# A change to a kernel

A Trainium2 kernel in Tile for eight cores. Each change is traced through the code before it is run; then its result is given, and at the end why.

## The inputs

From the reference program:

~~~python
D_MODEL = 1024
BATCH = 1
SEQ = 512
DEPTH = 2
N_A_LAYERS = DEPTH // 2
N_B_LAYERS = DEPTH - N_A_LAYERS
EPS = 1e-5
N_MOD = 9
D_FF = 2816
FFN_HALF = 0.5
SSM_EXPAND = 2
D_INNER = SSM_EXPAND * D_MODEL
SSM_HEADDIM = 64
SSM_HEADS = D_INNER // SSM_HEADDIM
SSM_GROUPS = 8
SSM_STATE = 128
CONV_WIDTH = 4
CHUNK = 128
CONV_DIM = D_INNER + 2 * SSM_GROUPS * SSM_STATE
IN_PROJ_DIM = D_INNER + CONV_DIM + SSM_HEADS
ATT_HEADS = 16
KV_HEADS = 4
HEAD_DIM = 64
WINDOW = 128
kernel_name = "yoco_mamba2_swa_sink_macaron_adaln"
~~~

The reference program's inputs, by name, type and shape, before any split over the cores:

~~~text
x: bfloat16 [1, 512, 1024]
c: bfloat16 [1, 1024]
ffn_norm_w: bfloat16 [2, 2, 1024]
ffn_w_gu: bfloat16 [2, 2, 1024, 5632]
ffn_w_down: bfloat16 [2, 2, 2816, 1024]
mod_w: bfloat16 [2, 1024, 9216]
mod_b: bfloat16 [2, 9216]
mix_norm_w: bfloat16 [2, 1024]
ssm_w_in: bfloat16 [1, 1024, 6176]
ssm_conv_w: bfloat16 [1, 4, 4096]
ssm_conv_b: bfloat16 [1, 4096]
ssm_dt_bias: bfloat16 [1, 32]
ssm_a_log: bfloat16 [1, 32]
ssm_d: bfloat16 [1, 32]
ssm_norm_w: bfloat16 [1, 2048]
ssm_w_out: bfloat16 [1, 2048, 1024]
kv_norm_w: bfloat16 [1024]
kv_mod_w: bfloat16 [1024, 2048]
kv_mod_b: bfloat16 [2048]
w_kv: bfloat16 [1024, 512]
b_kv: bfloat16 [512]
attn_w_q: bfloat16 [1, 1024, 1024]
attn_b_q: bfloat16 [1, 1024]
attn_sinks: bfloat16 [1, 16]
attn_w_o: bfloat16 [1, 1024, 1024]
attn_b_o: bfloat16 [1, 1024]
final_norm_w: bfloat16 [1024]
~~~

## The kernel

This version passes the check below.

~~~python
import einops
import numpy as np
from concourse import mybir
import concourse.bass as bass
from concourse.masks import make_identity
AF = mybir.ActivationFunctionType
OP = mybir.AluOpType
AX = mybir.AxisListType
BF = mybir.dt.bfloat16
HF = mybir.dt.float16
F32 = mybir.dt.float32
I32 = mybir.dt.int32
U16 = mybir.dt.uint16
ALL = ("core_a", "core_b", "hbm")
P = 128
EPS = 1e-5
DEPTH = 3
SEMS = 64
PW = 1000.0
XABUFS = 4
XA = 0.3
XB = 0.6
LN1, LN2 = 0.9406, -0.2518
YS = 1.0 / 256
NQ = 4
T = 128
def input_shard_spec():
    return {
        "c": (None, ALL),
        "mod_w": (None, ALL, None),
        "kv_mod_w": (ALL, None),
        "ffn_w_down": (None, None, ALL, None),
        "ssm_w_out": (None, ALL, None),
        "ssm_norm_w": (None, ALL),
        "ssm_dt_bias": (None, ALL),
        "ssm_a_log": (None, ALL),
        "ssm_d": (None, ALL),
        "attn_w_q": (None, None, ALL),
        "attn_b_q": (None, ALL),
        "attn_sinks": (None, ALL),
        "attn_w_o": (None, ALL, None),
    }
def kernel(tc, ins, outs):
    from contextlib import ExitStack
    with ExitStack() as es:
        _body(tc, ins, outs, es)
class Tl:
    def __init__(self, pool, shape, dt, name, psum=False, real=None, key=None):
        self.pool, self.shape, self.dt, self.name, self.psum, self.real = pool, shape, dt, name, psum, real
        row = np.empty([1] + list(shape[1:]), np.uint8)
        self.lo = row.__array_interface__["data"][0]
        self.arr = np.broadcast_to(row, shape)
        self.row = row
        self.acc = []
        self.ops = 0
        self.first = self.pe = None
        self.fin = 0.0
    def __getitem__(self, ix):
        return Vw(self, [("__getitem__", (ix,), {})], self.arr[ix], self.dt)
class Vw:
    def __init__(self, t, chain, arr, dt):
        self.t, self.chain, self.arr, self.dt = t, chain, arr, dt
    def _n(self, what, a, kw, arr, dt=None):
        return Vw(self.t, self.chain + [(what, a, kw)], arr, dt or self.dt)
    def __getitem__(self, ix):
        return self._n("__getitem__", (ix,), {}, self.arr[ix])
    def rearrange(self, pat, **kw):
        return self._n("rearrange", (pat,), kw, einops.rearrange(self.arr, pat, **kw))
    def unsqueeze(self, d):
        return self._n("unsqueeze", (d,), {}, np.expand_dims(self.arr, d))
    def to_broadcast(self, s):
        return self._n("to_broadcast", (s,), {}, np.broadcast_to(self.arr, s))
    def bitcast(self, dt):
        return self._n("bitcast", (dt,), {}, self.arr, dt)
    def span(self):
        a = self.arr
        if self.t.psum:
            return 0, self.t.row.size
        lo = a.__array_interface__["data"][0] - self.t.lo
        if lo < 0 or lo >= self.t.row.size:
            return 0, self.t.row.size
        return lo, lo + 1 + sum((n - 1) * s for n, s in zip(a.shape, a.strides))
    def real(self):
        r = self.t.real
        for what, a, kw in self.chain:
            r = getattr(r, what)(*a, **kw)
        return r
    def free(self):
        return int(np.prod(self.arr.shape[1:]))
def rl(x):
    return x.real() if isinstance(x, Vw) else x
class Op:
    __slots__ = ("eng", "dur", "fn", "pre", "suc", "left", "ready", "prio", "ix", "new", "tiles", "end", "vis", "res", "tab", "net", "start", "switch")
class Prog:
    SET = {AF.Silu: "S", AF.Exp: "E"}
    def __init__(self):
        self.ops = []
        self.prio = 0.0
        self.hold = ()
        self.pools = {}
        for e in ("tensor", "vector", "scalar", "gpsimd", "sync"):
            setattr(self, e, Eng(self, e))
    def tile(self, pool, shape, dt, name, bufs, psum=False):
        if name not in self.pools:
            self.pools[name] = [bufs, [(0.0, i) for i in range(bufs)],
                                [pool.tile(shape, dt, name=f"{name}_{i}") for i in range(bufs)]]
        t = Tl(pool, shape, dt, name, psum)
        t.key = name
        return t
    def add(self, eng, dur, fn, reads, writes, tab=None, net=None, after=()):
        o = Op()
        o.eng, o.dur, o.fn, o.tab, o.net = eng, dur, fn, tab, net
        o.prio, o.ix = self.prio, len(self.ops)
        o.pre, o.suc, o.new, o.tiles, o.res = {}, [], [], [], None
        acc = [(v, False) for v in reads] + [(v, True) for v in writes]
        for v, w in acc:
            lo, hi = v.span()
            for l2, h2, p, pw in v.t.acc:
                if (w or pw) and l2 < hi and lo < h2 and p is not o:
                    o.pre[p.ix] = p
        for v, w in acc:
            if not any(v.t is x for x in o.tiles):
                o.tiles.append(v.t)
                v.t.ops += 1
                if v.t.pool is not None:
                    if v.t.first is None:
                        v.t.first = o
                        o.new.append(v.t)
                    else:
                        o.pre[v.t.first.ix] = v.t.first
            lo, hi = v.span()
            if w:
                v.t.acc = [x for x in v.t.acc if not (lo <= x[0] and x[1] <= hi)]
            v.t.acc.append((lo, hi, o, w))
        for p in (*after, *self.hold):
            o.pre[p.ix] = p
        if eng == "tensor":
            t = writes[0].t
            if t.pe is not None:
                o.pre[t.pe.ix] = t.pe
            t.pe = o
        self.ops.append(o)
        return o
    def run(self, tc):
        ops = self.ops
        for o in ops:
            o.left = len(o.pre)
            o.ready = 0.0
            for p in o.pre.values():
                p.suc.append(o)
        for o in reversed(ops):
            o.end = o.dur + (sum(o.net) if o.net else 0.15) + max((p.end for p in o.suc), default=0.0)
        top = max(o.end for o in ops)
        for o in ops:
            o.prio = PW * o.prio + o.ix
        free = {e: 0.0 for e in ("tensor", "vector", "scalar", "gpsimd", "sync")}
        dma = [0.0]
        tab = "S"
        self.nc.scalar.preload_act_table_set("silu_and_others")
        cand = {e: [] for e in free}
        for o in ops:
            if not o.left:
                cand[o.eng].append(o)
        order = []
        while len(order) < len(ops):
            best = None
            for e, lst in cand.items():
                pick = None
                for o in lst:
                    t = max(free[e], o.ready)
                    ok = True
                    for tl in o.new:
                        slots = self.pools[tl.key][1]
                        if not slots:
                            ok = False
                            break
                        t = max(t, min(slots)[0])
                    if not ok:
                        continue
                    if o.tab and o.tab != tab:
                        t = t + 1.28
                    k = (t, o.prio, o.ix)
                    if pick is None:
                        pick = (k, o)
                    else:
                        (t2, p2, i2), o2 = pick
                        if t <= free[e] + 1e-9 and t2 <= free[e] + 1e-9 or abs(t - t2) < 0.05:
                            if (o.prio, o.ix) < (p2, i2):
                                pick = (k, o)
                        elif t < t2:
                            pick = (k, o)
                if pick and (best is None or pick[0][0] < best[0][0]):
                    best = pick
            if best is None:
                raise RuntimeError("no op can be placed: " + str([(e, [(o.ix, [t.name for t in o.new]) for o in l][:6]) for e, l in cand.items()]))
            (t, _, _), o = best
            e = o.eng
            cand[e].remove(o)
            for tl in o.new:
                slots = self.pools[tl.key][1]
                tl.slot = min(slots)[1]
                slots.remove(min(slots))
            o.switch = o.tab if o.tab and o.tab != tab else None
            tab = o.tab or tab
            o.start = t
            end = t + o.dur
            free[e] = end
            if o.net is not None:
                lag, busy, tail = o.net
                dma[0] = max(dma[0], end + lag) + busy
                vis = dma[0] + tail
            else:
                vis = end
            o.end = vis
            order.append(o)
            for tl in o.tiles:
                tl.ops -= 1
                tl.fin = max(tl.fin, vis)
                if tl.ops == 0 and tl.pool is not None:
                    self.pools[tl.key][1].append((tl.fin + 0.1, tl.slot))
            for s in o.suc:
                if o.net is not None:
                    r = vis
                elif s.eng == e:
                    r = vis + {"vector": 0.125, "scalar": 0.15, "tensor": 0.0, "gpsimd": 0.1, "sync": 0.0}[e]
                else:
                    r = vis + (0.2 if e == "tensor" else 0.15)
                s.ready = max(s.ready, r)
                s.left -= 1
                if not s.left:
                    cand[s.eng].append(s)
        order.sort(key=lambda o: (o.start, o.ix))
        for o in order:
            for tl in o.new:
                tl.real = self.pools[tl.key][2][tl.slot]
            if o.switch:
                self.nc.scalar.preload_act_table_set({"S": "silu_and_others", "E": "exp_and_others"}[o.switch])
            o.res = o.fn()
        self.total = max(o.end for o in ops)
class Eng:
    def __init__(self, prog, e):
        self.prog, self.e = prog, e
    def __getattr__(self, m):
        def call(*a, **kw):
            prog, e = self.prog, self.e
            views = [x for x in list(a) + list(kw.values()) if isinstance(x, Vw)]
            out = [kw[k] for k in ("out", "accum_out") if k in kw]
            if "out" not in kw:
                out.insert(0, a[0])
            out = [x for x in out if isinstance(x, Vw)]
            reads = [x for x in views if not any(x is y for y in out)]
            n = max(x.free() for x in views) if e != "tensor" else views[2].free() if len(views) > 2 else 1
            o0 = out[0]
            tab = None
            if e == "tensor":
                dur = max(n * 0.00052, 0.026) * (4 if views[1].dt == F32 else 1)
            elif e == "scalar":
                ps = any(x.t.psum for x in reads)
                dur = (0.05 if ps else 0.093) + 0.00084 * n + (0.093 if "accum_out" in kw else 0.0)
                tab = Prog.SET.get(a[2])
            elif e == "vector":
                half = all(x.dt not in (F32, I32) and not x.t.psum for x in views)
                ps = any(x.t.psum for x in views)
                if m == "scalar_tensor_tensor":
                    dur = 0.065 + 0.0012 * n
                elif m in ("tensor_scalar", "tensor_copy", "memset"):
                    dur = 0.065 + (0.00104 if ps else 0.00039 if half else 0.00077) * n
                    if isinstance(kw.get("scalar1"), Vw) and isinstance(kw.get("scalar2"), Vw):
                        dur += 0.12
                else:
                    dur = 0.065 + (0.00052 if half else 0.00104) * n
            else:
                dur = 0.1 + (0.0037 if m == "tensor_scalar" else 0.0019) * n
            nc = prog.nc
            def fn():
                return getattr(getattr(nc, e), m)(*[rl(x) for x in a], **{k: rl(v) for k, v in kw.items()})
            return prog.add(e, dur, fn, reads, out, tab)
        return call
def _body(tc, ins, outs, es):
    nc = tc.nc
    ins = {k: v[:] for k, v in ins.items()}
    G8 = [list(range(8))]
    cst = es.enter_context(tc.sbuf_pool(name="cst", bufs=1))
    psum = es.enter_context(tc.psum_pool(name="psum", bufs=1))
    R = Prog()
    R.nc = nc
    def ct(shape, dt, name):
        return Tl(None, shape, dt, name, real=cst.tile(shape, dt, name=name))
    def wt(shape, dt, name, bufs=3):
        return R.tile(cst, shape, dt, name, bufs)
    def gu_bank():
        return R.tile(psum, [P, 512], F32, "bk", 6, True)
    dn_bank = ms_bank = gu_bank
    def ex_bank():
        return R.tile(psum, [P, 512], F32, "ex", 2, True)
    R.prio = -10
    pid = nc.sync.partition_id()
    pida = nc.scalar.partition_id()
    chain = []
    def dma(eng, out, in_, after=None):
        def fn():
            d = getattr(nc, eng).dma_start(out=rl(out), in_=rl(in_))
            if after is not None:
                tc.add_manual_dep(d.ins, after.res.ins.name,
                                  mybir.DependencyInfo(mybir.DependencyClass.Sync, mybir.DependencyReason.DATA),
                                  reason="bounded load backlog")
            return d
        v = out if isinstance(out, Vw) else in_
        us = v.free() * P * 2 / 330e3
        return R.add(eng, 0.39, fn, [x for x in (in_,) if isinstance(x, Vw)], [x for x in (out,) if isinstance(x, Vw)],
                     net=(0.65, us, 0.9), after=[after] if after is not None else [])
    def dmas(eng, pairs, tile):
        def fn():
            for o, i in pairs:
                r = getattr(nc, eng).dma_start(out=rl(o), in_=i)
            return r
        us = sum(o.free() * o.arr.shape[0] for o, _ in pairs) * 2 / 330e3
        R.add(eng, 0.39 * len(pairs), fn, [], [tile], net=(0.65, us, 0.9))
    def load(out, in_):
        chain.append(dma("sync", out, in_, chain[-DEPTH] if len(chain) >= DEPTH + 1 else None))
    def load2(out, in_, n, ax):
        w = out.arr.shape[ax] // n
        for i in range(n):
            ix = (slice(None),) * ax + (slice(i * w, (i + 1) * w if i < n - 1 else out.arr.shape[ax]),)
            load(out[ix], in_[ix])
    c_sb = ct([P, 1], BF, name="c_sb")
    dma("scalar", c_sb[:], ins["c"].rearrange("o p -> p o"))
    modw = [ct([P, 9 * 1024], BF, name=f"modw{l}") for l in range(2)]
    kvmw = ct([P, 2048], BF, name="kvmw")
    load2(modw[0][:, 0:2048], ins["mod_w"][0, :, 0:2048], 2, 1)
    R.add("scalar", 0.97, lambda: None, [], [])
    R.add("sync", 0.95, lambda: None, [], [])
    def sndt():
        return wt([P, 8, 8, 16], HF, name="snd")
    def row1k(t, n):
        return t[0:n].bitcast(BF).rearrange("p a b c -> p (a b c)")
    xot = sndt()
    xo = row1k(xot, P)
    xpairs = [(xo[32 * t:32 * t + 16, :], ins["x"][0, bass.ds(pida * 16 + t * T, 16), :]) for t in range(NQ)]
    dmas("scalar", xpairs, xot[:])
    rowsA = ct([104, P], BF, name="rowsA")
    rowsB = ct([P, P], BF, name="rowsB")
    rows2 = ct([32, P], BF, name="rows2")
    mbr = ins["mod_b"].rearrange("l (j c) -> l j c", c=P)
    dmas("scalar", [(rowsA[0:72, :], mbr[0]),
                    (rowsA[72:104, :], ins["ffn_norm_w"].rearrange("a b (k c) -> (a b k) c", c=P))], rowsA[:])
    gu = []
    dn = []
    def load_gu(l, i):
        if l == 0:
            both = ct([P, 8 * 704 + 3 * 1024], BF, name=f"ffw{l}{i}")
        else:
            both = modw[i]
        w = both[:, 0:8 * 704].rearrange("p (k f) -> p k f", k=8)
        v = ins["ffn_w_gu"][l, i].rearrange("(k p) f -> p k f", p=P)
        for k0, k1 in ((0, 2), (2, 5), (5, 8)):
            load(w[:, k0:k1, 0:352], v[:, k0:k1, bass.ds(pid * 352, 352)])
            load(w[:, k0:k1, 352:704], v[:, k0:k1, bass.ds(pid * 352 + 2816, 352)])
        gu.append(both)
    def load_dn(l, i):
        d = gu[2 * l + i][:, 8 * 704:8 * 704 + 3 * 1024].rearrange("p (k f) -> p k f", k=3)
        load2(d[:, 0:2, :], ins["ffn_w_down"][l, i, 0:256, :].rearrange("(k p) d -> p k d", p=P), 2, 1)
        load(d[0:96, 2, :], ins["ffn_w_down"][l, i, 256:352, :])
        dn.append(d)
    load_gu(0, 0)
    load_dn(0, 0)
    load2(modw[0][:, 2048:5120], ins["mod_w"][0, :, 2048:5120], 3, 1)
    R.prio = 0.1
    pidq = pid
    dmas("sync", [(rowsB[0:72, :], mbr[1]),
                  (rowsB[72:88, :], ins["mix_norm_w"].rearrange("a (k c) -> (a k) c", c=P)),
                  (rowsB[88:96, :], ins["kv_norm_w"].rearrange("(k c) -> k c", c=P)),
                  (rowsB[96:112, :], ins["kv_mod_b"].rearrange("(k c) -> k c", c=P)),
                  (rowsB[112:120, :], ins["final_norm_w"].rearrange("(k c) -> k c", c=P)),
                  (rowsB[120:128, :], ins["attn_b_o"].rearrange("a (k c) -> (a k) c", c=P))], rowsB[:])
    R.prio = -10
    win = ct([P, 8, 772], BF, name="win")
    wi = ins["ssm_w_in"][0].rearrange("(k p) f -> p k f", p=P)
    load2(win[:, :, 260:516], wi[:, :, bass.ds(pid * 256 + 2048, 256)], 2, 1)
    load(win[:, :, 516:644], wi[:, :, bass.ds(pid * P + 4096, P)])
    load(win[:, :, 644:772], wi[:, :, bass.ds(pid * P + 5120, P)])
    load2(win[:, :, 0:256], wi[:, :, bass.ds(pid * 256, 256)], 2, 1)
    load(win[:, :, 256:260], wi[:, :, bass.ds(pid * 4 + 6144, 4)])
    R.prio = 0.1
    cw = ins["ssm_conv_w"][0]
    dma("sync", rows2[0:4, :], cw[:, bass.ds(pidq * 256, P)])
    dma("sync", rows2[4:8, :], cw[:, bass.ds(pidq * 256 + P, P)])
    dma("sync", rows2[8:12, :], cw[:, bass.ds(pidq * P + 2048, P)])
    dma("sync", rows2[12:16, :], cw[:, bass.ds(pidq * P + 3072, P)])
    cb = ins["ssm_conv_b"]
    cbrow = ct([1, 512], BF, name="cbrow")
    dma("sync", cbrow[:, 0:256], cb[:, bass.ds(pidq * 256, 256)])
    dma("sync", cbrow[:, 256:384], cb[:, bass.ds(pidq * P + 2048, P)])
    dma("sync", cbrow[:, 384:512], cb[:, bass.ds(pidq * P + 3072, P)])
    dma("sync", rows2[16:18, :], ins["ssm_norm_w"].rearrange("o (a c) -> (o a) c", a=2))
    dma("sync", rows2[18:19, :], ins["attn_b_q"])
    kvs = pid // 2
    for j in range(2):
        dma("sync", rows2[19:20, 64 * j:64 * j + 64], ins["b_kv"].unsqueeze(0)[:, bass.ds(kvs * 64, 64)])
    hv = ct([P, 4, 4], BF, name="hv")
    dma("sync", hv[:, 0, :], ins["ssm_dt_bias"].broadcast_to([P, 4]))
    dma("sync", hv[:, 1, :], ins["ssm_a_log"].broadcast_to([P, 4]))
    dma("sync", hv[:, 2, :], ins["ssm_d"].broadcast_to([P, 4]))
    dma("sync", hv[:, 3, 0:2], ins["attn_sinks"].broadcast_to([P, 2]))
    bv = ct([P, 64], BF, name="bv")
    dma("sync", bv[:], ins["b_kv"].unsqueeze(0)[:, bass.ds(kvs * 64 + 256, 64)].broadcast_to([P, 64]))
    R.prio = -10
    wout = ct([P, 2, 1024], BF, name="wout")
    load2(wout[:], ins["ssm_w_out"][0].rearrange("(k p) d -> p k d", p=P), 2, 1)
    load2(modw[0][:, 5120:9216], ins["mod_w"][0, :, 5120:9216], 4, 1)
    load2(modw[1][:], ins["mod_w"][1], 9, 1)
    load2(kvmw[:], ins["kv_mod_w"], 2, 1)
    load_gu(0, 1)
    load_dn(0, 1)
    wkk = ct([P, 8, P], BF, name="wkk")
    wv = ct([P, 8, 64], BF, name="wv")
    wkvv = ins["w_kv"].rearrange("(k p) f -> p k f", p=P)
    for j in range(2):
        load(wkk[:, :, 64 * j:64 * j + 64], wkvv[:, :, bass.ds(kvs * 64, 64)])
    load(wv[:], wkvv[:, :, bass.ds(kvs * 64 + 256, 64)])
    wq = ct([P, 8, P], BF, name="wq")
    load(wq[:], ins["attn_w_q"][0].rearrange("(k p) f -> p k f", p=P))
    wo = ct([P, 1024], BF, name="wo")
    load(wo[:], ins["attn_w_o"][0])
    ident = ct([P, P], BF, name="ident")
    R.add("gpsimd", 0.4, lambda: make_identity(nc, ident.real[:]), [], [ident[:]])
    ones = ct([P, P], BF, name="ones")
    R.vector.memset(ones[:], 1.0)
    tri = ct([P, P], BF, name="tri")
    R.gpsimd.affine_select(out=tri[:], in_=ones[:], compare_op=OP.is_ge, fill=0.0, base=0,
                            pattern=[[1, P]], channel_multiplier=-1)
    strict = ct([P, P], BF, name="strict")
    R.gpsimd.affine_select(out=strict[:], in_=ones[:], compare_op=OP.is_gt, fill=0.0, base=0,
                            pattern=[[-1, P]], channel_multiplier=1)
    tri32 = ct([P, P], F32, name="tri32")
    R.gpsimd.tensor_copy(tri32[:], tri[:])
    ones32 = ct([P, P], F32, name="ones32")
    R.gpsimd.tensor_copy(ones32[:], ones[:])
    Gt = [ct([P, 8, T], HF, name=f"G{h}") for h in range(NQ)]
    Gk = [ct([P, 8, T], HF, name=f"Gk{h}") for h in range(NQ)]
    Rt = [ct([P, 8, T], HF, name=f"R{h}") for h in range(NQ)]
    M1 = ct([P, 8, 16], F32, name="M1")
    M2 = ct([P, 8, 3], F32, name="M2")
    M3 = ct([P, 8, 15], F32, name="M3")
    M2g = ct([P, 8, 3], F32, name="M2g")
    M3g = ct([P, 8, 15], F32, name="M3g")
    cc = es.enter_context(tc.collective(
        replica_groups=G8, sems=SEMS,
        shared_outs=[t.real[:] for t in (*Gt, *Gk, *Rt, M1, M2, M3, M2g, M3g)]))
    semi = iter(cc.sems)
    def send(dst, src, dt, **how):
        s = next(semi)
        def fn():
            d, r = rl(dst), rl(src)
            if dt is not None:
                d, r = d.bitcast(dt), r.bitcast(dt)
            inc = cc.remote_dma_broadcast_einops(d, r, remote_sem=s, **how)
            cc.wait_inc(s, inc, acquire=[rl(dst)])
        size = dst.free() * (4 if dst.dt == F32 else 2)
        R.add("gpsimd", 0.06, fn, [src], [dst], net=(0.33, 0.000356 * size, 0.33))
    def a2a(dst, src):
        send(dst, src, None, rearrange="R P S F -> S P R F")
    def ag(dst, src, dt=U16):
        send(dst, src, dt, repeat="R P F -> S P R F")
    caf = ct([P, 1], F32, name="caf")
    R.scalar.activation(caf[:], c_sb[:], AF.Silu)
    ca = ct([P, 2], BF, name="ca")
    R.vector.tensor_copy(ca[:, 0:1], caf[:])
    R.vector.tensor_sub(ca[:, 1:2], caf[:], ca[:, 0:1])
    mod = ct([P, 20, 8], F32, name="mod")
    def mod_part(items, M, bank, Mg=None):
        n = len(items)
        ps = bank()
        for i, (w, col) in enumerate(items):
            for b in range(8):
                o = i * 8 + b if Mg is None else b * n + i
                R.tensor.matmul(ps[:, 2 * o:2 * o + 2], w[:, col + b * P: col + (b + 1) * P], ca[:], start=True, stop=True)
        snd = ct([P, 8 * n], F32, name=f"snd{n}")
        R.vector.tensor_reduce(out=snd[:], in_=ps[:, 0:16 * n].rearrange("p (o e) -> p o e", e=2), axis=AX.X, op=OP.add)
        if Mg is None:
            ag(M[:], snd[:], F32)
            red = ct([P, n, 8], F32, name=f"red{n}")
            R.vector.tensor_reduce(out=red[:].rearrange("p i b -> p (i b)"), in_=M[:].rearrange("p r f -> p f r"), axis=AX.X, op=OP.add)
            return red[:]
        a2a(M[:], snd[:].rearrange("p (s i) -> p s i", s=8))
        red = ct([P, n], F32, name=f"red{n}")
        R.vector.tensor_reduce(out=red[:], in_=M[:].rearrange("p r f -> p f r"), axis=AX.X, op=OP.add)
        ag(Mg[:], red[:], F32)
        return Mg[:].rearrange("p r i -> p i r")
    def transpose_rows(rw, n, name, bank=ms_bank):
        ps = bank()
        R.tensor.matmul(ps[:, 0:n], rw[0:n, :], ident[0:n, 0:n], start=True, stop=True)
        t = ct([P, n], F32, name=name)
        R.vector.tensor_copy(t[:], ps[:, 0:n])
        return t
    def blk(t, lo, n=1):
        v = t[:, lo * 8:(lo + n) * 8]
        return v.rearrange("p (j b) -> p j b", b=8) if n > 1 else v
    red1 = mod_part([(modw[0], 0), (modw[0], 1024)], M1, ms_bank)
    xT = ct([P, NQ, 8, 16], F32, name="xT")
    ps0 = []
    for q in range(NQ):
        pst = gu_bank()
        for b in range(8):
            R.tensor.matmul(pst[:, b * 16:(b + 1) * 16], xo[32 * q:32 * q + 16, b * P:(b + 1) * P], ident[32 * q:32 * q + 16, 32 * q:32 * q + 16], start=True, stop=True)
        pv = pst[:, 0:P].rearrange("p (b t) -> p b t", b=8)
        R.vector.tensor_copy(xT[:, q], pv)
        sq = wt([P, 8, 16], BF, name="sq")
        R.scalar.activation(sq[:], pv, AF.Square)
        p0 = gu_bank()
        for b in range(8):
            R.tensor.matmul(p0[:, 0:16], ones[:], sq[:, b, :], start=(b == 0), stop=(b == 7))
        ps0.append(p0)
    vecA = transpose_rows(rowsA, 104, "vecA")
    R.vector.tensor_add(mod[:, 0:2], red1, blk(vecA, 0, 2))
    amul = ct([P, 7, 8], F32, name="amul")
    R.vector.scalar_tensor_tensor(out=amul[:, 0], in0=mod[:, 1], scalar=1.0, in1=blk(vecA, 9), op0=OP.add, op1=OP.mult)
    gates = ct([P, 6, 8], F32, name="gates")
    def rsqrt_small(out, ss, n, scale, eps):
        p = out.arr.shape[0]
        K = (16.0 / 5.0) ** 2
        def w(nm, dt=F32):
            return wt([p, n], dt, name=f"rq_{nm}{n}_{p}")
        v = w("v")
        R.vector.tensor_scalar(out=v[:], in0=ss, scalar1=K * scale, scalar2=K * eps, op0=OP.mult, op1=OP.add)
        y = w("y")
        R.vector.tensor_scalar(out=y[:].bitcast(I32), in0=v[:].bitcast(I32), scalar1=-0.5, scalar2=float(0x5F3759DF) - 2.0 ** 31, op0=OP.mult, op1=OP.add)
        r = w("r")
        if n == 1:
            R.vector.tensor_scalar(out=r[:], in0=y[:], scalar1=v[:], scalar2=y[:], op0=OP.mult, op1=OP.mult)
        else:
            b = w("b")
            R.vector.tensor_mul(b[:], y[:], v[:])
            R.vector.tensor_mul(r[:], b[:], y[:])
        t1, t2 = w("t"), w("u")
        R.vector.scalar_tensor_tensor(out=t1[:], in0=r[:], scalar=-4.2, in1=r[:], op0=OP.add, op1=OP.mult)
        R.vector.scalar_tensor_tensor(out=t2[:], in0=t1[:], scalar=7.0, in1=r[:], op0=OP.add, op1=OP.mult)
        R.vector.scalar_tensor_tensor(out=out, in0=t2[:], scalar=-7.0, in1=y[:], op0=OP.add, op1=OP.mult)
    def tb(ap):
        return ap.unsqueeze(1).to_broadcast([P, 8, 16])
    def cb_(ap):
        return ap.unsqueeze(2).to_broadcast([P, 8, 16])
    def targets(stage, q):
        return [(stage, Gt[q])] + ([(6, Gk[q])] if stage == 3 else [])
    def scaled(stage, q, eng=None):
        out = []
        for st, dst in targets(stage, q):
            t = wt([P, 8, 16], F32, name="xa", bufs=XABUFS)
            (eng or R.gpsimd).tensor_mul(t[:], xT[:, q], cb_(amul[:, st]))
            out.append(t)
        return out
    def modulated(stage, q, xa, rs):
        for (st, dst), t in zip(targets(stage, q), xa):
            R.vector.tensor_mul(t[:], t[:], tb(rs))
            pay = wt([P, 8, 16], HF, name="pay")
            R.vector.tensor_add(pay[:], t[:], cb_(mod[:, (0, 3, 6, 9, 12, 15, 18)[st]]))
            if st in (1, 6):
                send(dst[:], pay[:], U16, repeat="R P B F -> S P B (R F)")
            else:
                ag(dst[:], pay[:].rearrange("p b t -> p (b t)"))
    def send_x(stage, q):
        xs = xT[:, q]
        sq = wt([P, 8, 16], BF, name="sq")
        R.scalar.activation(sq[:], xs, AF.Square)
        ps = ex_bank()
        if stage < 6:
            for b in range(8):
                R.tensor.matmul(ps[:, 0:16], ones[:], sq[:, b, :], start=(b == 0), stop=(b == 7))
            pend["f", q] = ps, scaled(stage, q)
            return
        for b in range(8):
            R.tensor.matmul(ps[0:16, 0:1], sq[:, b, :], ones[:, 0:1], start=(b == 0), stop=(b == 7))
        uf = wt([P, 8, 16], HF, name="uf")
        R.vector.tensor_mul(uf[:], xs, cb_(blk(vec["N"], 14)))
        pf = [dn_bank(), dn_bank()]
        for b in range(8):
            R.tensor.matmul(pf[b // 4][0:16, (b % 4) * P:(b % 4 + 1) * P], uf[:, b, :], ident[:], start=True, stop=True)
        pend["f", q] = ps, pf
    def send_h(stage, q):
        ps, more = pend.pop(("f", q))
        if stage < 6:
            rs = wt([P, 16], F32, name="rs")
            rsqrt_small(rs[:], ps[:, 0:16], 16, 1.0 / 1024, EPS)
            modulated(stage, q, more, rs[:])
            return
        rs = wt([16, 1], F32, name="rsf")
        rsqrt_small(rs[:], ps[0:16, 0:1], 1, 1.0 / 1024, EPS)
        pay = row1k(sndt(), 16)
        R.scalar.activation(pay[:, 0:512], more[0][0:16, :], AF.Copy, scale=rs[:])
        R.vector.tensor_scalar(out=pay[:, 512:1024], in0=more[1][0:16, :], scalar1=rs[:], scalar2=None, op0=OP.mult)
        fin = Gt[q][:].bitcast(BF).rearrange("p r d -> p (r d)")
        send(fin, pay, U16, repeat="R P F -> S (R P) F")
        dma("sync", outs[0][0, q * T:(q + 1) * T, :], fin)
    def reduce_update(g, q, bias=None):
        Rq = Rt[q]
        xs = xT[:, q]
        t4 = wt([P, 4, T], HF, name="t4", bufs=2)
        R.vector.tensor_add(t4[:], Rq[:, 0:4, :], Rq[:, 4:8, :])
        t2 = wt([P, 2, T], HF, name="t2")
        R.vector.tensor_add(t2[:], t4[:, 0:2, :], t4[:, 2:4, :])
        ys = wt([P, 8, 16], F32, name="ys")
        R.vector.tensor_add(ys[:].rearrange("p b t -> p (b t)"), t2[:, 0, :], t2[:, 1, :])
        if bias is not None:
            R.vector.tensor_add(ys[:], ys[:], cb_(bias))
        R.vector.tensor_mul(ys[:], ys[:], cb_(gates[:, g]))
        R.vector.tensor_add(xs, ys[:], xs)
    def gb(G, k):
        return G[:, :, k * 16:(k + 1) * 16]
    def gs(G, k):
        return G[:, k, :]
    def proj(o, w, lo, m, G, gb):
        for k in range(8):
            R.tensor.matmul(o, w[:, k, lo:lo + m], gb(G, k), start=(k == 0), stop=(k == 7))
    pend = {}
    def partial_out(q, wblocks, act):
        pend[q] = (wblocks, act)
    def finish_out(q):
        wblocks, act = pend.pop(q)
        snd = sndt()
        nk = len(act)
        for pr in range(2):
            pd = dn_bank()
            for j in range(4):
                for k in range(nk):
                    R.tensor.matmul(pd[:, j * T:(j + 1) * T], wblocks(k, 4 * pr + j), act[k], start=(k == 0), stop=(k == nk - 1))
            R.scalar.activation(snd[:, :, 4 * pr:4 * pr + 4, :], pd[:].rearrange("p (b s t) -> p s b t", b=4, s=8), AF.Copy)
        a2a(Rt[q][:], snd[:].rearrange("p s b t -> p s (b t)"))
    def ffn(f, q):
        w = gu[f]
        pg, pu = gu_bank(), gu_bank()
        for ps, base in ((pg, 0), (pu, 352)):
            for t in range(3):
                for k in range(8):
                    lo = k * 704 + base + t * P
                    R.tensor.matmul(ps[:, t * T:(t + 1) * T], w[:, lo:lo + P], gb(Gt[q], k), start=(k == 0), stop=(k == 7))
        s = wt([P, 3, T], F32, name="s", bufs=2)
        R.scalar.activation(s[:], pg[:, 0:384].rearrange("p (t c) -> p t c", t=3), AF.Silu)
        act = wt([P, 3, T], HF, name="act")
        R.vector.tensor_mul(act[:], s[:], pu[:, 0:384].rearrange("p (t c) -> p t c", t=3))
        ms = [P, P, 96]
        partial_out(q, lambda k, d: dn[f][0:ms[k], k, d * P:(d + 1) * P], [act[0:ms[k], k, :] for k in range(3)])
    for q in range(NQ):
        rs = wt([P, 16], F32, name="rs")
        rsqrt_small(rs[:], ps0[q][:, 0:16], 16, 1.0 / 1024, EPS)
        modulated(0, q, scaled(0, q, R.vector if q == 0 else R.gpsimd), rs[:])
    mb = {}
    vec = {}
    def mamba_setup():
        vecB = transpose_rows(rows2, 20, "vecB")
        mb["vecB"] = vecB
        dgc = ct([P, 16, P], BF, name="dgc")
        for i in range(16):
            R.vector.tensor_scalar(out=dgc[:, i, :], in0=ident[:], scalar1=vecB[:, i:i + 1], scalar2=0.5, op0=OP.mult, op1=OP.mult)
        mb["dgc"] = dgc
        mb["half"] = ct([1, T], BF, name="half")
        R.vector.memset(mb["half"][:], 0.5)
        hvf = ct([P, 4, 4], F32, name="hvf")
        R.vector.tensor_copy(hvf[:, 0:3, :], hv[:, 0:3, :])
        R.vector.tensor_copy(hvf[:, 3, 0:2], hv[:, 3, 0:2])
        mb["hvf"] = hvf
        Dd = ct([P, 4, P], BF, name="Dd")
        for i in range(4):
            R.vector.tensor_scalar(out=Dd[:, i, :], in0=ident[:], scalar1=hvf[:, 2, i:i + 1], scalar2=YS, op0=OP.mult, op1=OP.mult)
        mb["Dd"] = Dd
        mb["tp"] = [ct([P, 4, T + 3], HF, name=f"tp{h}") for h in range(NQ)]
        R.vector.memset(mb["tp"][0][:, :, 0:3], 0.0)
        mb["aneg"] = ct([P, 4], F32, name="aneg")
        mb["state"] = [ct([P, 256], F32, name=f"st{i}") for i in range(2)]
        mb["stateb"] = [ct([P, 256], HF, name=f"stb{i}") for i in range(2)]
    def heads(ap):
        return ap.rearrange("p (h c) -> p h c", h=4)
    def bc(ap):
        return ap.unsqueeze(2).to_broadcast([P, 4, 64])
    def mamba(q):
        vecB, dgc, tp = mb["vecB"], mb["dgc"], mb["tp"]
        pz = gu_bank()
        for k in range(8):
            R.tensor.matmul(pz[:, 0:260], gs(Gt[q], k), win[:, k, 0:260], start=(k == 0), stop=(k == 7))
        thz = wt([P, 256], F32, name="thz", bufs=2)
        R.scalar.activation(thz[:], pz[:, 0:256], AF.Tanh, scale=0.5)
        zs = wt([P, 256], F32, name="zs", bufs=2)
        R.vector.scalar_tensor_tensor(out=zs[:], in0=thz[:], scalar=1.0, in1=pz[:, 0:256], op0=OP.add, op1=OP.mult)
        v = wt([P, 4], F32, name="dtv")
        R.vector.tensor_add(v[:], pz[:, 256:260], hv[:, 0, :])
        nv = wt([P, 4], F32, name="dtn")
        R.vector.scalar_tensor_tensor(out=nv[:], in0=v[:], scalar=-1.0, in1=v[:], op0=OP.mult, op1=OP.min)
        ev = wt([P, 4], F32, name="dte")
        e0 = R.scalar.activation(ev[:], nv[:], AF.Exp)
        if q == 0:
            R.hold = (e0,)
            R.scalar.activation(mb["aneg"][:], hv[:, 1, :], AF.Exp)
            R.hold = ()
            R.vector.tensor_scalar(out=mb["aneg"][:], in0=mb["aneg"][:], scalar1=-1.0, scalar2=None, op0=OP.mult)
        z0 = wt([P, 4], F32, name="dt0")
        R.vector.tensor_scalar(out=z0[:], in0=ev[:], scalar1=LN2, scalar2=LN1, op0=OP.mult, op1=OP.add)
        z1 = wt([P, 4], F32, name="dt1")
        R.vector.tensor_mul(z1[:], z0[:], ev[:])
        ez = wt([P, 4], F32, name="dtez")
        R.scalar.activation(ez[:], z1[:], AF.Exp)
        num = wt([P, 4], F32, name="dtnum")
        R.vector.scalar_tensor_tensor(out=num[:], in0=ev[:], scalar=1.0, in1=ez[:], op0=OP.add, op1=OP.subtract)
        den = wt([P, 4], F32, name="dtden")
        R.vector.scalar_tensor_tensor(out=den[:], in0=ev[:], scalar=1.0, in1=ez[:], op0=OP.add, op1=OP.add)
        rden = wt([P, 4], F32, name="dtrd")
        R.vector.reciprocal(rden[:], den[:])
        qt = wt([P, 4], F32, name="dtqt")
        R.vector.tensor_mul(qt[:], num[:], rden[:])
        lv = wt([P, 4], F32, name="dtl")
        R.vector.scalar_tensor_tensor(out=lv[:], in0=qt[:], scalar=2.0, in1=z1[:], op0=OP.mult, op1=OP.add)
        dt = wt([P, 4], F32, name="dt")
        R.vector.scalar_tensor_tensor(out=dt[:], in0=v[:], scalar=0.0, in1=lv[:], op0=OP.max, op1=OP.add)
        a = wt([P, 4], F32, name="dta")
        R.vector.tensor_mul(a[:], dt[:], mb["aneg"][:])
        pcs = ms_bank()
        for o, w in ((0, tri32), (4, ones32)):
            R.tensor.matmul(pcs[:, o:o + 4], w[:], a[:], start=True, stop=True)
        d3 = wt([P, 3, 4], F32, name="d3")
        R.vector.tensor_copy(d3[:, 0:2], pcs[:, 0:8].rearrange("p (a h) -> p a h", a=2))
        R.vector.tensor_sub(d3[:, 2], d3[:, 1], d3[:, 0])
        dx = wt([P, 3, 4], F32, name="dx")
        R.scalar.activation(dx[:], d3[:], AF.Exp)
        dtd = wt([P, 4], F32, name="dtd")
        R.vector.tensor_mul(dtd[:], dt[:], dx[:, 2])
        Ts = wt([P, 4, P], HF, name="Ts", bufs=2)
        pseg = gu_bank()
        for hd in range(4):
            R.vector.tensor_scalar(out=Ts[:, hd, :], in0=strict[:], scalar1=a[:, hd:hd + 1], scalar2=None, op0=OP.mult)
            R.tensor.matmul(pseg[:, hd * P:(hd + 1) * P], Ts[:, hd, :], tri[:], start=True, stop=True)
        L = wt([P, 4, P], HF, name="L", bufs=2)
        R.scalar.activation(L[:], pseg[:].rearrange("p (h l) -> p h l", h=4), AF.Exp)
        pxb = gu_bank()
        for j in range(4):
            proj(pxb[:, j * T:(j + 1) * T], win, 260 + j * P, P, Gt[q], gs)
        R.scalar.activation(tp[q][:, :, 3:3 + T], pxb[:].rearrange("p (j t) -> p j t", j=4), AF.Copy)
        if q:
            R.vector.tensor_copy(tp[q][:, :, 0:3], tp[q - 1][:, :, T:T + 3])
        pc = dn_bank()
        for j in range(4):
            for k in range(4):
                R.tensor.matmul(pc[:, j * T:(j + 1) * T], dgc[:, 4 * j + k, :], tp[q][:, j, k:k + T], start=(k == 0), stop=False)
            R.tensor.matmul(pc[:, j * T:(j + 1) * T], cbrow[:, j * P:(j + 1) * P], mb["half"][:], start=False, stop=True)
        cv = wt([P, 4, T], HF, name="cv")
        th = wt([P, 512], F32, name="th", bufs=2)
        R.scalar.activation(th[:], pc[:], AF.Tanh)
        R.vector.scalar_tensor_tensor(out=cv[:].rearrange("p j t -> p (j t)"), in0=th[:], scalar=1.0, in1=pc[:], op0=OP.add, op1=OP.mult)
        ptk = gu_bank()
        for i in range(3):
            R.tensor.matmul(ptk[:, i * P:(i + 1) * P], cv[:, i, :], ident[:], start=True, stop=True)
        xt = wt([P, 384], HF, name="xt")
        R.scalar.activation(xt[:], ptk[:, 0:384], AF.Copy)
        X = wt([P, 4, 64], HF, name="X")
        R.gpsimd.tensor_mul(X[:], heads(xt[:, 0:256]), bc(dt[:]))
        pcb = ms_bank()
        R.tensor.matmul(pcb[:, 0:P], cv[:, 2, :], cv[:, 3, :], start=True, stop=True)
        CB = wt([P, P], HF, name="CB")
        R.vector.scalar_tensor_tensor(out=CB[:], in0=pcb[:, 0:P], scalar=YS, in1=tri[:], op0=OP.mult, op1=OP.mult)
        Mt = wt([P, 4, P], HF, name="Mt", bufs=2)
        R.vector.tensor_mul(Mt[:], L[:], CB[:].unsqueeze(1).to_broadcast([P, 4, P]))
        py = gu_bank()
        for hd in range(4):
            o = py[:, hd * 64:(hd + 1) * 64]
            R.tensor.matmul(o, mb["Dd"][:, hd, :], xt[:, hd * 64:(hd + 1) * 64], start=True, stop=False)
            R.tensor.matmul(o, Mt[:, hd, :], X[:, hd, :], start=False, stop=True)
        y2 = wt([P, 256], F32, name="y2", bufs=2)
        if q:
            R.tensor.matmul(py[:, 256:512], cv[:, 3, :], mb["stateb"][(q + 1) % 2][:], start=True, stop=True)
            yo = wt([P, 256], F32, name="yo", bufs=3)
            R.vector.tensor_mul(heads(yo[:]), heads(py[:, 256:512]), bc(dx[:, 0]))
            R.vector.tensor_add(y2[:], py[:, 0:256], yo[:])
            R.gpsimd.tensor_mul(y2[:], y2[:], zs[:])
        else:
            R.vector.tensor_mul(y2[:], py[:, 0:256], zs[:])
        if q < NQ - 1:
            Xd = wt([P, 4, 64], HF, name="Xd")
            R.gpsimd.tensor_mul(Xd[:], heads(xt[:, 0:256]), bc(dtd[:]))
            pst_ = ms_bank()
            R.tensor.matmul(pst_[:, 0:256], xt[:, 256:384], Xd[:].rearrange("p h c -> p (h c)"), start=True, stop=True)
            st, so = mb["state"][q % 2], mb["state"][(q + 1) % 2]
            if q == 0:
                R.vector.tensor_copy(st[:], pst_[:, 0:256])
            else:
                tm = wt([P, 256], F32, name="yo", bufs=3)
                R.gpsimd.tensor_mul(heads(tm[:]), heads(so[:]), bc(dx[:, 1]))
                R.vector.tensor_add(st[:], pst_[:, 0:256], tm[:])
            R.scalar.activation(mb["stateb"][q % 2][:], st[:], AF.Copy, scale=YS)
        sqm = wt([P, 256], BF, name="sqm", bufs=1)
        ssg = wt([P, 1], F32, name="ssg")
        R.scalar.activation(sqm[:], y2[:], AF.Square, accum_out=ssg[:])
        gr = wt([P, 1], F32, name="gr")
        rsqrt_small(gr[:], ssg[:], 1, 1.0 / 256, EPS * YS * YS * 4.0)
        yn = wt([P, 256], HF, name="yn")
        R.scalar.activation(yn[:], y2[:], AF.Copy, scale=gr[:])
        pyt = ms_bank()
        for i in range(2):
            R.tensor.matmul(pyt[:, i * P:(i + 1) * P], yn[:, i * P:(i + 1) * P], ident[:], start=True, stop=True)
        ynT = wt([P, 2, P], HF, name="ynT")
        for i in range(2):
            R.scalar.activation(ynT[:, i, :], pyt[:, i * P:(i + 1) * P], AF.Copy, scale=vecB[:, 16 + i:17 + i])
        partial_out(q, lambda k, d: wout[:, k, d * P:(d + 1) * P], [ynT[:, 0, :], ynT[:, 1, :]])
    at = {}
    def attn_setup():
        m = ct([P, 256], BF, name="mask")
        R.gpsimd.memset(m[:], 0.0)
        R.gpsimd.affine_select(out=m[:, 0:P], in_=m[:, 0:P], compare_op=OP.is_gt, fill=-1e30, base=0, pattern=[[1, P]], channel_multiplier=-1)
        R.gpsimd.affine_select(out=m[:, P:256], in_=m[:, P:256], compare_op=OP.is_ge, fill=-1e30, base=0, pattern=[[-1, P]], channel_multiplier=1)
        at["mask"] = m
        at["kT"] = ct([P, 512], HF, name="kT")
        at["qz"] = [ct([P, 2, T], HF, name=f"qz{i}") for i in range(NQ)]
        for z in at["qz"]:
            R.gpsimd.memset(z[:], 0.0)
        at["v"] = ct([P, NQ, 64], HF, name="v")
    def kv(q):
        pk = gu_bank()
        proj(pk[:, 0:T], wkk, 0, P, Gk[q], gs)
        for k in range(8):
            R.tensor.matmul(pk[:, T:T + 64], gs(Gk[q], k), wv[:, k, :], start=(k == 0), stop=(k == 7))
        R.vector.tensor_scalar(out=at["kT"][:, q * T:(q + 1) * T], in0=pk[:, 0:T], scalar1=mb["vecB"][:, 19:20], scalar2=None, op0=OP.add)
        R.vector.tensor_add(at["v"][:, q, :], pk[:, T:T + 64], bv[:])
    def attn(n):
        pq = gu_bank()
        proj(pq[:, 0:T], wq, 0, P, Gt[n], gb)
        qT = at["qz"][n]
        for hd in range(2):
            r = slice(64 * hd, 64 * hd + 64)
            R.vector.tensor_scalar(out=qT[r, hd, :], in0=pq[r, 0:T], scalar1=mb["vecB"][r, 18:19], scalar2=None, op0=OP.add)
        k0 = max(n - 1, 0)
        nk = n + 1 - k0
        w = nk * P
        ps = gu_bank()
        for hd in range(2):
            o = ps[:, hd * w:(hd + 1) * w]
            R.tensor.matmul(o, qT[:, hd, :], at["kT"][:, k0 * P:(n + 1) * P], start=True, stop=False)
            R.tensor.matmul(o, ident[:], at["mask"][:, 256 - w:256], start=False, stop=True)
        psv = ps[:, 0:2 * w].rearrange("p (h k) -> p h k", h=2)
        sink = mb["hvf"][:, 3, 0:2]
        mx = wt([P, 2], F32, name="mx")
        R.vector.tensor_reduce(out=mx[:], in_=psv, axis=AX.X, op=OP.max)
        m = wt([P, 2], F32, name="m")
        R.vector.scalar_tensor_tensor(out=m[:], in0=mx[:], scalar=0.125, in1=sink, op0=OP.mult, op1=OP.max)
        nm = wt([P, 2], F32, name="nm")
        R.vector.tensor_scalar(out=nm[:], in0=m[:], scalar1=-1.0, scalar2=None, op0=OP.mult)
        sm = wt([P, 2], F32, name="sm")
        R.vector.tensor_sub(sm[:], sink, m[:])
        es_ = wt([P, 2], F32, name="es_")
        R.scalar.activation(es_[:], sm[:], AF.Exp)
        pe = wt([P, 4, P], HF, name="L", bufs=2)[:].rearrange("p a b -> p (a b)").rearrange("p (h k) -> p h k", h=2)
        den = wt([P, 2], F32, name="den")
        for hd in range(2):
            R.scalar.activation(pe[:, hd, 0:w], psv[:, hd, :], AF.Exp, bias=nm[:, hd:hd + 1], scale=0.125, accum_out=den[:, hd:hd + 1])
        R.vector.tensor_add(den[:], den[:], es_[:])
        rd = wt([P, 2], F32, name="rd")
        R.vector.reciprocal(rd[:], den[:])
        pn = wt([P, 4, P], HF, name="Mt", bufs=2)[:].rearrange("p a b -> p (a b)").rearrange("p (h k) -> p h k", h=2)
        for hd in range(2):
            R.vector.tensor_scalar(out=pn[:, hd, 0:w], in0=pe[:, hd, 0:w], scalar1=rd[:, hd:hd + 1], scalar2=None, op0=OP.mult)
        pt = gu_bank()
        for hd in range(2):
            for kb in range(nk):
                j = hd * nk + kb
                R.tensor.matmul(pt[:, j * P:(j + 1) * P], pn[:, hd, kb * P:(kb + 1) * P], ident[:], start=True, stop=True)
        pT = wt([P, 4, P], HF, name="Ts", bufs=2)
        R.scalar.activation(pT[:, 0:2 * nk, :], pt[:, 0:2 * w].rearrange("p (j q) -> p j q", q=P), AF.Copy)
        po = ms_bank()
        for hd in range(2):
            for kb in range(nk):
                R.tensor.matmul(po[64 * hd:64 * hd + 64, 0:P], at["v"][:, k0 + kb, :], pT[:, hd * nk + kb, :], start=(kb == 0), stop=(kb == nk - 1))
        oT = wt([P, T], HF, name="oT")
        R.vector.tensor_copy(oT[:], po[:, 0:P])
        partial_out(n, lambda k, d: wo[:, d * P:(d + 1) * P], [oT[:]])
    def mods2():
        red2 = mod_part([(modw[0], 1024 * j) for j in range(2, 5)], M2, ms_bank, M2g)
        vec["N"] = transpose_rows(rowsB, P, "vecN")
        R.vector.tensor_add(mod[:, 2:5], red2, blk(vecA, 2, 3))
        gate_amul([(0, 2, 0.5)], [(1, 4, blk(vec["N"], 9))])
    def gate_amul(gs, ams):
        for g, col, sc in gs:
            R.vector.tensor_scalar(out=gates[:, g], in0=mod[:, col], scalar1=sc, scalar2=None, op0=OP.mult)
        for st, scc, nv in ams:
            R.vector.scalar_tensor_tensor(out=amul[:, st], in0=mod[:, scc], scalar=1.0, in1=nv, op0=OP.add, op1=OP.mult)
    def mods3():
        items = [(modw[0], 1024 * j) for j in range(5, 9)] + [(modw[1], 1024 * j) for j in range(9)] + [(kvmw, 0), (kvmw, 1024)]
        red3 = mod_part(items, M3, ms_bank, M3g)
        vN = vec["N"]
        R.vector.tensor_add(mod[:, 5:9], red3[:, 0:4], blk(vecA, 5, 4))
        R.vector.tensor_add(mod[:, 9:18], red3[:, 4:13], blk(vN, 0, 9))
        R.vector.tensor_add(mod[:, 18:20], red3[:, 13:15], blk(vN, 12, 2))
        gate_amul([(1, 5, 1.0), (2, 8, 0.5), (3, 11, 0.5), (4, 14, 1.0), (5, 17, 0.5)],
                  [(2, 7, blk(vecA, 10)), (3, 10, blk(vecA, 11)), (4, 13, blk(vN, 10)), (5, 16, blk(vecA, 12)), (6, 19, blk(vN, 11))])
    ffn_ = [0, None, 1, 2, None, 3]
    def compute(stage, q):
        if stage == 1:
            mamba(q)
        elif stage == 4:
            attn(q)
        else:
            ffn(ffn_[stage], q)
            if stage == 3:
                kv(q)
    slots = [(stage, q) for stage in range(6) for q in range(NQ)]
    for n, (stage, q) in enumerate(slots):
        R.prio = n
        compute(stage, q)
        finish_out(q)
        if n == 0:
            R.prio = 0.5
            mods2()
            R.prio = 0.2
            mamba_setup()
        if n == 2:
            R.prio = 3.5
            mods3()
            attn_setup()
            for i in range(2):
                load_gu(1, i)
                load_dn(1, i)
        R.prio = n + XA
        reduce_update(stage, q, bias=blk(vec["N"], 15) if stage == 4 else None)
        send_x(stage + 1, q)
        R.prio = n + XB
        send_h(stage + 1, q)
    with tc.manual_schedule():
        R.run(tc)
    print("estimate", R.total)
~~~

## The check

Each version is built for the chip and then run in the instruction-level simulator with its race detector on. The run must end, and the outputs must be finite and agree with the reference within bounds. A version can fail by a data race, a semaphore race, a deadlock, NaN or inf, wrong values, a read of memory that it has not written, or a refusal by the build. The simulator fills memory that was never written with NaN and refuses most reads of bytes that still belong to an earlier tile. Tile gives a tile its slot at its first write; tiles of one tag take their slots in the order in which the code first writes them, while other ready work may be reordered; a deadlock over slots is found when the kernel is built.

## Change 1, to the kernel above

~~~diff
--- before.py
+++ after.py
@@ -327,22 +327,24 @@
     dma("scalar", c_sb[:], ins["c"].rearrange("o p -> p o"))
     modw = [ct([P, 9 * 1024], BF, name=f"modw{l}") for l in range(2)]
     kvmw = ct([P, 2048], BF, name="kvmw")
-    load2(modw[0][:, 0:2048], ins["mod_w"][0, :, 0:2048], 2, 1)
+    load(modw[0][:, 0:2048], ins["mod_w"][0, :, 0:2048])
     R.add("scalar", 0.97, lambda: None, [], [])
     R.add("sync", 0.95, lambda: None, [], [])
     def sndt():
         return wt([P, 8, 8, 16], HF, name="snd")
     def row1k(t, n):
         return t[0:n].bitcast(BF).rearrange("p a b c -> p (a b c)")
-    xot = sndt()
-    xo = row1k(xot, P)
-    xpairs = [(xo[32 * t:32 * t + 16, :], ins["x"][0, bass.ds(pida * 16 + t * T, 16), :]) for t in range(NQ)]
-    dmas("scalar", xpairs, xot[:])
+    xot = [sndt() for _ in range(2)]
+    xo = [row1k(xot[min(t, 1)], P)[32 * t:32 * t + 16] for t in range(NQ)]
+    def xsrc(p, t):
+        return ins["x"][0, bass.ds(p * 16 + t * T, 16), :]
+    dmas("scalar", [(xo[0], xsrc(pida, 0))], xot[0][:])
+    dmas("sync", [(xo[t], xsrc(pid, t)) for t in range(1, NQ)], xot[1][:])
     rowsA = ct([104, P], BF, name="rowsA")
     rowsB = ct([P, P], BF, name="rowsB")
     rows2 = ct([32, P], BF, name="rows2")
     mbr = ins["mod_b"].rearrange("l (j c) -> l j c", c=P)
-    dmas("scalar", [(rowsA[0:72, :], mbr[0]),
+    dmas("sync", [(rowsA[0:72, :], mbr[0]),
                     (rowsA[72:104, :], ins["ffn_norm_w"].rearrange("a b (k c) -> (a b k) c", c=P))], rowsA[:])
     gu = []
     dn = []
@@ -366,6 +368,7 @@
     load_dn(0, 0)
     load2(modw[0][:, 2048:5120], ins["mod_w"][0, :, 2048:5120], 3, 1)
     R.prio = 0.1
+    R.hold = (chain[6],)
     pidq = pid
     dmas("sync", [(rowsB[0:72, :], mbr[1]),
                   (rowsB[72:88, :], ins["mix_norm_w"].rearrange("a (k c) -> (a k) c", c=P)),
@@ -374,6 +377,7 @@
                   (rowsB[112:120, :], ins["final_norm_w"].rearrange("(k c) -> k c", c=P)),
                   (rowsB[120:128, :], ins["attn_b_o"].rearrange("a (k c) -> (a k) c", c=P))], rowsB[:])
     R.prio = -10
+    R.hold = ()
     win = ct([P, 8, 772], BF, name="win")
     wi = ins["ssm_w_in"][0].rearrange("(k p) f -> p k f", p=P)
     load2(win[:, :, 260:516], wi[:, :, bass.ds(pid * 256 + 2048, 256)], 2, 1)
@@ -382,6 +386,7 @@
     load2(win[:, :, 0:256], wi[:, :, bass.ds(pid * 256, 256)], 2, 1)
     load(win[:, :, 256:260], wi[:, :, bass.ds(pid * 4 + 6144, 4)])
     R.prio = 0.1
+    R.hold = (chain[8],)
     cw = ins["ssm_conv_w"][0]
     dma("sync", rows2[0:4, :], cw[:, bass.ds(pidq * 256, P)])
     dma("sync", rows2[4:8, :], cw[:, bass.ds(pidq * 256 + P, P)])
@@ -405,6 +410,7 @@
     bv = ct([P, 64], BF, name="bv")
     dma("sync", bv[:], ins["b_kv"].unsqueeze(0)[:, bass.ds(kvs * 64 + 256, 64)].broadcast_to([P, 64]))
     R.prio = -10
+    R.hold = ()
     wout = ct([P, 2, 1024], BF, name="wout")
     load2(wout[:], ins["ssm_w_out"][0].rearrange("(k p) d -> p k d", p=P), 2, 1)
     load2(modw[0][:, 5120:9216], ins["mod_w"][0, :, 5120:9216], 4, 1)
@@ -502,7 +508,7 @@
     for q in range(NQ):
         pst = gu_bank()
         for b in range(8):
-            R.tensor.matmul(pst[:, b * 16:(b + 1) * 16], xo[32 * q:32 * q + 16, b * P:(b + 1) * P], ident[32 * q:32 * q + 16, 32 * q:32 * q + 16], start=True, stop=True)
+            R.tensor.matmul(pst[:, b * 16:(b + 1) * 16], xo[q][:, b * P:(b + 1) * P], ident[32 * q:32 * q + 16, 32 * q:32 * q + 16], start=True, stop=True)
         pv = pst[:, 0:P].rearrange("p (b t) -> p b t", b=8)
         R.vector.tensor_copy(xT[:, q], pv)
         sq = wt([P, 8, 16], BF, name="sq")
@@ -640,6 +646,7 @@
         ms = [P, P, 96]
         partial_out(q, lambda k, d: dn[f][0:ms[k], k, d * P:(d + 1) * P], [act[0:ms[k], k, :] for k in range(3)])
     for q in range(NQ):
+        R.prio = -10 + 0.1 * q
         rs = wt([P, 16], F32, name="rs")
         rsqrt_small(rs[:], ps0[q][:, 0:16], 16, 1.0 / 1024, EPS)
         modulated(0, q, scaled(0, q, R.vector if q == 0 else R.gpsimd), rs[:])
~~~

### Trace

1. Hunks in order.
(a) `load2(modw[0][:, 0:2048], ..., 2, 1)` becomes one `load`; the DMA list `chain` is one entry shorter.
(b) `xot` becomes two `snd` tiles (tag bufs 3), and `xo` becomes a list of four 16-row views. Row block 0 loads from scalar with `pida`, blocks 1 to 3 from sync with `pid`.
(c) The `rowsA` load moves from scalar to sync.
(d) `R.hold = (chain[6],)` around the `rowsB` load, then cleared.
(e) `R.hold = (chain[8],)` around `rows2`, `cbrow`, `hv` and `bv`, then cleared.
(f) The transpose reads `xo[q][:, ...]`.
(g) `R.prio = -10 + 0.1 * q` in the stage-0 loop.

2. Hunk (a): are all bytes still written? `load2` with n=2 wrote columns 0:1024 and 1024:2048. One `load` writes 0:2048 of the same 128 partitions, from the same source slice. The first `mod_part` reads columns 0 to 2047 of `modw[0]`, all covered. The next load starts at 2048, leaving no gap.

3. Indices of `chain`. Entry 0 is `modw`. `load_gu(0, 0)` runs three k ranges with two loads each: entries 1 to 6. `load_dn(0, 0)` adds two halves and a tail: 7, 8, 9. The `modw` 2048:5120 load adds 10, 11, 12. At hunk (d) the list has 13 entries, so `chain[6]` exists and is the last gate/up load. At (e) it is longer, and `chain[8]` is the second half of the down weights. No index error.

4. Backlog rule: `chain[-DEPTH] if len(chain) >= DEPTH + 1`, with DEPTH 3. Entries 0 to 3 have no predecessor; entry 4 takes `chain[-3]` = entry 1; entry 12 takes entry 9. `fn` uses `after.res.ins.name`, so the earlier op must have been emitted. `after=[after]` puts it into `o.pre`, its start is strictly earlier, and `order.sort` keeps it first. Every chain op returns `d`, so `res` has `.ins`. The no-op on sync and the `dmas` calls are not in `chain`.

5. Can the holds form a cycle? `add` executes `o.pre[p.ix] = p` for held ops. `chain[6]` and `chain[8]` have smaller `ix` than every held op, and every edge in `add` goes to an already created op. The graph stays acyclic. The held ops write only `ct` tiles, which take no slot. Does a hold leak into compute? `R.hold = ()` stands before `win` and before `wout`. The use in `mamba` sets `(e0,)` and clears to `()`, and no hold is open there to be lost.
The hold is a placement rule only and gives no hardware wait. The held DMAs touch `rowsB`, `rows2` and the rest, disjoint from the weights, so none is needed. Readers of those rows still depend on the DMA writes through the views and through Tile.

6. Hunk (b), shapes. `row1k(xot[min(t, 1)], P)` is `[128, 1024]` BF: 8*8*16 = 1024 two-byte elements. `[32 * t:32 * t + 16]` gives 16 rows. t=0: tile 0, partitions 0 to 15. t=1: tile 1, partitions 32 to 47. t=3: tile 1, partitions 96 to 111. The source `[0, ds(p * 16 + t * T, 16), :]` is 16 by 1024, with the same row numbers as before. For core 7 and t=3 it is rows 112+384 = 496 to 511, inside 512.
Register owner: scalar uses `pida`, from `nc.scalar.partition_id()`; sync uses `pid`, from `nc.sync.partition_id()`. Each is read on its own engine.

7. Does the scheduler see the dependencies? Each `dmas` declares `[tile]`, the full view, so `span` is the whole row. The numpy row is broadcast with partition stride 0, so slicing partitions leaves the data pointer at `t.lo`; the merged free axes stay a view. A matmul reading `xo[q]` has `v.t` equal to the right `Tl`, its span overlaps the write, and `o.pre` gets the DMA. In `fn`, `rl(o)` resolves through `t.real`, which `for tl in o.new` sets just before `o.res = o.fn()`, since the `dmas` op is the first toucher. Tile then orders the real DMA and matmul.

8. Hunk (f). The views are 16 rows; `[:, b * P:(b + 1) * P]` gives `[16, 128]`. The other operand is `ident[32q:32q+16, 32q:32q+16]`, at the same start partition 0/32/64/96, which is a legal row group. Output `[128, 16]` F32 goes to the same bank columns. Are unwritten partitions of either tile read? For tile 0 only q=0 reads, rows 0 to 15; for tile 1, q=1 to 3 read their own rows. Nothing else is read before those slots are taken for sends.

9. Slots of `snd`: two of three are now held at start. `finish_out` for (0,0) needs one; it takes the third or a freed one. The holders are released when the x transposes end, and these need only x, `ident` and a bank. In `finish_out` four-column blocks `4*pr` for pr 0 and 1 write all of the tile, so no leftover x bytes are sent. In the final stage `row1k(sndt(), 16)` writes columns 0:512 and 512:1024 of the rows it sends. A reused slot is the same real tile, whose read-after and write-after orders Tile tracks. SBUF use is unchanged, since bufs stays 3.

10. Hunk (c): `rowsA` rows 0:72 and 72:104 are both written, by sync, before `transpose_rows(rowsA, 104, ...)` reads 104 rows. The `[tile]` argument is again `rowsA[:]`. Neither source uses a register. These are plain copies without cast, legal from sync.

11. Hunk (g): can the new priorities starve a slot? `prio` becomes -10000 + 100q + ix. The tags involved are `rs`, `rq_*` (3 each), `xa` (4) and `pay` (3). The `bk` banks (6) hold at most four `p0`, and each is released by the first rsqrt op, which waits only for a `rq_v` slot. `rq_v` is freed once `b` is computed. An `rs` slot waits for `xa`, which waits for `amul` and the M1 exchange; the matmuls of M1 need one bank and no `rs`.
With four `p0` held there are still two banks for `pst`, M1 or `vecA`, each drained by one or two ops. Later-stage users of these tags become ready only after earlier payloads have gone out, and never need a waiting stage-0 op in order to free their slot. Placement ends.
`R.prio` is left at -9.7 after the loop, but the slot loop sets `R.prio = n` before the next add.

12. Exchanges. The number of `send` calls and of `next(semi)` is unchanged. All cores emit the same program from the same estimate, so any change in gpsimd order is the same on every core. Reuse of `Gt[q]` across cores rests on data: stage 1 writes follow the receipt of every core's `Rt[q]` part, which each core sends after reading `Gt[q]`. `Rt[q]` is likewise rewritten only after all cores sent the next `Gt[q]`, after reading `Rt[q]`. Priorities do not remove these edges.

13. Weighing. No printed line loses a writer, a dependency or a legal operand. The riskiest new access is the matmul read of `xo[1]` to `xo[3]` from the second `snd` tile, filled by three sync DMAs. It is closed by `dmas("sync", ..., xot[1][:])`, with Tile ordering each real DMA. A small residue stays with the shifted placement order. The forecast is a pass.

Verdict before the run: it passes the check (chance of passing: 89 in 100).

### Result

The version passed the check.

## Why change 1 passed

A near version read memory that it had not written, or went out of bounds:

~~~text
concourse.bass_interp.WorkerFailure: Worker process crashed during simulation: 2 (exit code 1), 3 (exit code 1), 4 (exit code 1), 6 (exit code 1), 7 (exit code 1), 8 (exit code 1)
Worker 2 raised ValueError: snd_0_108: access pattern [[32768, 4], [1, 16384]] at element offset 0, with 2-byte elements, spans bytes [0, 32768) of each partition, counted from the tensor's first byte there, but the tensor's bytes there are [0, 2048). On trn2 a run past the end does not wrap into the next partition: it lands on whatever is allocated after the tensor in the same one. Keep the access inside the tensor, or allocate one tensor that covers the whole range
[cut]
~~~

From that version to this one:

~~~diff
--- before.py
+++ after.py
@@ -310,8 +310,8 @@
         return R.add(eng, 0.39, fn, [x for x in (in_,) if isinstance(x, Vw)], [x for x in (out,) if isinstance(x, Vw)],
                      net=(0.65, us, 0.9), after=[after] if after is not None else [])
-    def dmas(eng, pairs, tile, view=lambda o: o):
+    def dmas(eng, pairs, tile):
         def fn():
             for o, i in pairs:
-                r = getattr(nc, eng).dma_start(out=view(rl(o)), in_=i)
+                r = getattr(nc, eng).dma_start(out=rl(o), in_=i)
             return r
         us = sum(o.free() * o.arr.shape[0] for o, _ in pairs) * 2 / 330e3
@@ -335,8 +335,10 @@
     def row1k(t, n):
         return t[0:n].bitcast(BF).rearrange("p a b c -> p (a b c)")
-    xot = sndt()
-    xo = row1k(xot, P)
-    xq = ins["x"][0].rearrange("(q r t) d -> r q t d", r=8, t=16)[bass.ds(pida, 1)].rearrange("r q t d -> (r q) t d")
-    dmas("scalar", [(xo, xq)], xot[:], lambda o: o.rearrange("(q u) d -> q u d", q=NQ)[:, 0:16])
+    xot = [sndt() for _ in range(2)]
+    xo = [row1k(xot[min(t, 1)], P)[32 * t:32 * t + 16] for t in range(NQ)]
+    def xsrc(p, t):
+        return ins["x"][0, bass.ds(p * 16 + t * T, 16), :]
+    dmas("scalar", [(xo[0], xsrc(pida, 0))], xot[0][:])
+    dmas("sync", [(xo[t], xsrc(pid, t)) for t in range(1, NQ)], xot[1][:])
     rowsA = ct([104, P], BF, name="rowsA")
     rowsB = ct([P, P], BF, name="rowsB")
@@ -507,5 +509,5 @@
         pst = gu_bank()
         for b in range(8):
-            R.tensor.matmul(pst[:, b * 16:(b + 1) * 16], xo[32 * q:32 * q + 16, b * P:(b + 1) * P], ident[32 * q:32 * q + 16, 32 * q:32 * q + 16], start=True, stop=True)
+            R.tensor.matmul(pst[:, b * 16:(b + 1) * 16], xo[q][:, b * P:(b + 1) * P], ident[32 * q:32 * q + 16, 32 * q:32 * q + 16], start=True, stop=True)
         pv = pst[:, 0:P].rearrange("p (b t) -> p b t", b=8)
         R.vector.tensor_copy(xT[:, q], pv)
~~~

The change could most easily break where four separated 16-row blocks of x land in SBUF. The passing version builds each as its own destination, `row1k(xot[min(t, 1)], P)[32 * t:32 * t + 16]`. That is 16 partitions one row apart, with 1024 two-byte elements in each, or 2048 bytes. `dmas` issues one `dma_start` per pair.

The near version made a single DMA through `o.rearrange("(q u) d -> q u d", q=NQ)[:, 0:16]`. Dim 0 then steps 32 rows of 1024, the message's `[32768, 4]`. The 16 rows of each block merge into `[1, 16384]`, which is 32768 bytes in one partition against the tensor's `[0, 2048)`.

The deciding rule stands in the message and in the Trainium skill's pages on SBUF and DMA: only dim 0 selects partitions, and a later step or run stays in the same partition and passes the end of the tensor's row. The skill says such a DMA builds and runs on trn2, mis-addressing data; this kernel on a chip is not run.

Each matmul reads the same 16-row view that its DMA filled, and `[tile]` in `dmas` gives the placement its dependency.

The trace in hindsight. The forecast was right. Step 6 decided it: tile 0 takes partitions 0 to 15, tile 1 takes 32 to 47 and 96 to 111 at its ends, each view `[16, 1024]`, so dim 0 alone walks partitions. It never put that rule into words. Steps 7 and 8 close the dependency and the operands. Recounted: 13 `chain` entries, entry 4 after entry 1, rows 496 to 511 for core 7, two of three `snd` slots. Step 11's "never need a waiting stage-0 op" was asserted rather than run through the placement; the pass settles it for this build, as it does the "small residue" on placement order in step 13.

To carry over. When a load into separated partition blocks is merged or split, write out the SBUF-side access pattern and check that only dim 0 steps partitions and that later dims stay within the tensor's bytes in one partition.
